# A change to a kernel

A Trainium2 kernel in Tile. Each change is traced through the code before it is run; then its result is given, and at the end why.

## The inputs

From the reference program:

~~~python
D_MODEL = 1024
BATCH = 1
SEQ = 1024
DEPTH = 2
CHUNK = 64
N_A_LAYERS = DEPTH // 2
N_B_LAYERS = DEPTH - N_A_LAYERS
GMLP_BLOCK = 128
GMLP_WIDTH = D_MODEL
GMLP_GROUPS = 8
GMLP_GROUP_DIM = GMLP_WIDTH // GMLP_GROUPS
N_HEADS = 16
HEAD_DIM = D_MODEL // N_HEADS
LEFT_CHUNKS = 8
BAND = (LEFT_CHUNKS + 1) * CHUNK
PAD = LEFT_CHUNKS * CHUNK
REL_CLIP = 128
REL_SIZE = 2 * REL_CLIP + 1
D_FF = ((8 * D_MODEL // 3 + 127) // 128) * 128
CONV_WIDTH = 3
EPS = 1e-6
NEG_INF = -1e30
kernel_name = "hybrid_gmlp_chunkattn_yoco_convffn"
_drawn_inputs = setup_inputs
def setup_inputs(seed: int = 0) -> dict:
    key = jax.random.key(seed)
    ks = jax.random.split(key, 20)
    nrm = lambda k, shape, s: jax.random.normal(k, shape, jnp.float32) * s
    gain = lambda k, shape: 1.0 + nrm(k, shape, 0.02)
    HD = N_HEADS * HEAD_DIM
    return {
        "x": nrm(ks[0], (BATCH, SEQ, D_MODEL), 1.0),
        "a_norm_g": gain(ks[1], (N_A_LAYERS, D_MODEL)),
        "a_w_in": nrm(ks[2], (N_A_LAYERS, D_MODEL, 2 * GMLP_WIDTH), D_MODEL ** -0.5),
        "a_v_norm_g": gain(ks[3], (N_A_LAYERS, GMLP_WIDTH)),
        "a_w_s": nrm(ks[4], (N_A_LAYERS, GMLP_GROUPS, GMLP_BLOCK, GMLP_BLOCK), GMLP_BLOCK ** -0.5),
        "a_b_s": 1.0 + nrm(ks[5], (N_A_LAYERS, GMLP_GROUPS, GMLP_BLOCK), 0.01),
        "a_w_out": nrm(ks[6], (N_A_LAYERS, GMLP_WIDTH, D_MODEL), GMLP_WIDTH ** -0.5),
        "kv_norm_g": gain(ks[7], (D_MODEL,)),
        "w_kv": nrm(ks[8], (D_MODEL, 2 * HD), D_MODEL ** -0.5),
        "b_norm_g": gain(ks[9], (N_B_LAYERS, D_MODEL)),
        "b_w_q": nrm(ks[10], (N_B_LAYERS, D_MODEL, HD), D_MODEL ** -0.5),
        "b_rel_bias": nrm(ks[11], (N_B_LAYERS, N_HEADS, REL_SIZE), 0.5),
        "b_w_o": nrm(ks[12], (N_B_LAYERS, HD, D_MODEL), HD ** -0.5),
        "f_norm_g": gain(ks[13], (DEPTH, D_MODEL)),
        "f_w_in": nrm(ks[14], (DEPTH, D_MODEL, 2 * D_FF), D_MODEL ** -0.5),
        "f_conv_w": nrm(ks[15], (DEPTH, CONV_WIDTH, 2 * D_FF), CONV_WIDTH ** -0.5),
        "f_conv_b": nrm(ks[16], (DEPTH, 2 * D_FF), 0.01),
        "f_w_down": nrm(ks[17], (DEPTH, D_FF, D_MODEL), D_FF ** -0.5),
        "final_norm_g": gain(ks[18], (D_MODEL,)),
    }
def setup_inputs(seed=0):
    import zlib
    import numpy as np
    out = dict(_drawn_inputs(seed))
    spreads = {}
    factors = {'a_norm_g': 2.825,
     'a_v_norm_g': 6.2,
     'a_b_s': 8.0,
     'kv_norm_g': 8.0,
     'b_norm_g': 8.0,
     'f_norm_g': 3.267,
     'f_conv_b': 6.822,
     'final_norm_g': 8.412,
     'b_rel_bias': 3.492}
    for name, (base, spread) in spreads.items():
        noise = np.random.default_rng([zlib.crc32(name.encode()), seed]).standard_normal(out[name].shape)
        drawn = base * np.exp(spread * noise) if base else spread * noise
        out[name] = __import__('jax').numpy.asarray(drawn.astype(out[name].dtype))
    for name, factor in factors.items():
        out[name] = (out[name] * factor).astype(out[name].dtype)
    return out
~~~

## The kernel

This version passes the check below. Parts that the changes do not touch are left out, as marked.

~~~python
from contextlib import ExitStack
from itertools import chain, cycle
import numpy as np
import concourse.bass as bass
import concourse.tile as tile
from concourse import mybir
from concourse._compat import with_exitstack
F32 = mybir.dt.float32
F32R = mybir.dt.float32r
AF = mybir.ActivationFunctionType
ALU = mybir.AluOpType
AX = mybir.AxisListType
PSUM = bass.MemoryType.PSUM
DRAM = bass.MemoryType.DRAM
P = 128
T = 1024
D = 1024
H = 512
KD = D // P
NB = T // P
FF = 2816
# ... lines 22 to 28 stand in the diff
C_AG, C_VG, C_KVG, C_BG, C_FG = 0, 8, 16, 24, 32
C_CW = 48
C_CB = C_CW + 2 * 3 * 2 * NF
C_B256 = C_CB + 2 * 2 * NF
C_N = C_B256 + NH
def f32(ap):
    return ap.bitcast(F32)
@with_exitstack
def trunk(ctx: ExitStack, tc: tile.TileContext, x, a_win, a_wv, a_wst, a_bs, a_wout, w_kv, w_q, w_o,
          f_win, f_wdown, bias, cst, consts, fgain, out):
    nc = tc.nc
    V, S, G = nc.vector, nc.scalar, nc.gpsimd
    ctx.enter_context(tc.manual_schedule(engines={mybir.EngineType.PE}))
    clock, pending, inside = [0.0], [], [False]
    behind = {}
    def tick(n=H):
        clock[0] += max(n / 2400, 0.107) + 0.0025
        if inside[0]:
            return
        inside[0] = True
        while pending and pending[0][0] <= clock[0]:
            pending.pop(0)[2]()
        inside[0] = False
    def put_off(us, fn):
        pending.append((clock[0] + us, len(pending), fn))
        pending.sort(key=lambda e: e[0])
    def catch_up():
        while pending:
            pending.pop(0)[2]()
    cp = ctx.enter_context(tc.tile_pool(name="cp", bufs=1))
    yp = ctx.enter_context(tc.tile_pool(name="yp", bufs=16))
    wp = ctx.enter_context(tc.tile_pool(name="wp", bufs=4))
    dp = ctx.enter_context(tc.tile_pool(name="dp", bufs=1, space=DRAM))
    psum = {}
    def open_psum(n, bufs, small=4):
        psum["ctx"], psum["n"] = ExitStack(), n
        psum["a"] = psum["ctx"].enter_context(tc.tile_pool(name="pj", bufs=bufs, space=PSUM, reuse_waits="tile"))
        open_small(small)
    def open_small(bufs=4):
        psum["s"] = psum["ctx"].enter_context(tc.tile_pool(name="sm", bufs=bufs, space=PSUM, reuse_waits="tile"))
    raws = {}
    def open_raw(bufs):
        raws["ctx"] = ExitStack()
        raws["p"] = raws["ctx"].enter_context(tc.tile_pool(name="wr", bufs=bufs, reuse_waits="tile"))
    def new_raw(shape, name="raw"):
        return raws["p"].tile(shape, F32, tag="raw", name=name)
    def open_places():
        psum["ctx"], psum["turn"] = ExitStack(), ExitStack()
        psum["up"], psum["gate"] = [None] * 2, [None] * 2
        for i, ctx, side in ((0, "ctx", "right"), (1, "turn", "left")):
            pool = psum[ctx].enter_context(tc.tile_pool(name=f"pl{i}", bufs=1, space=PSUM, side=side, reuse_waits="tile"))
# ... lines 80 to 86 left out
    def psS(name):
        if "banks" in psum:
            return next(psum["banks"])
        return psum["s"].tile([P, H], F32, tag="ps", name=name)
    cc = cp.tile([P, C_N], F32, name="cc")
    ident = cp.tile([P, P], F32, name="ident")
# ... lines 93 to 95 left out
    nc.scalar.dma_start(cc, cst)
    G.memset(ones, 1.0)
    ones_r = cp.tile([P, P], F32R, name="ones_r")
    S.copy(ones_r, ones)
    G.memset(mhalf, -0.5)
    def col(c):
        return cc[:, c:c + 1]
    def split(hi, lo, src, eng=V):
        behind[S] = S.copy(hi, src)
        return eng.tensor_tensor(lo, src, f32(hi), op=ALU.subtract)
    class Halves:
        def __init__(self, tiles):
            self.tiles = [t.rearrange("p (k c) -> p k c", c=P) for t in tiles]
        def __getitem__(self, i):
# ... lines 110 to 123 stand in the diff
        for i in range(2):
            split(*ws[i], raw.rearrange("p k c -> p (k c)")[:, halves[i]], lo if lo and i else V)
        return tuple(Halves(t) for t in zip(*ws))
    def proj(ps, w, xs):
        for _ in products(ps, w, xs, range(KD), KD - 1):
            pass
    def products(ps, w, xs, ks, last, first=0):
        wh, wl = w
        n = ps.shape[1]
        for k in ks:
            while xs[k] is None:
                pending.pop(0)[2]()
            nc.tensor.matmul(ps, wh[:, k, :], xs[k][0], start=k == first, stop=False)
            tick(n)
            yield
            nc.tensor.matmul(ps, wl[:, k, :], xs[k][0], start=False, stop=False)
            tick(n)
            yield
        for k in ks:
            nc.tensor.matmul(ps, wh[:, k, :], xs[k][1], start=False, stop=k == last)
            tick(n)
            yield
    halves = [slice(0, H), slice(H, T)]
    def rstd_of(sums, n, pool):
        v = pool.tile([P, NB], F32, tag="st", name="st")
        r = pool.tile([P, NB], F32, tag="st", name="st")
        behind["mean"] = V.tensor_scalar(v[:, :n], sums, 1.0 / D, EPS, op0=ALU.mult, op1=ALU.add)
        behind[G] = G.tensor_tensor(r[:, :n], v[:, :n], mhalf[:, :n], op=ALU.pow)
# ... lines 152 to 160 left out
        rr = pool.tile([P, NB], F32R, tag="st", name="rr")
# ... lines 162 to 170 left out
    def square_sum(acc, h, m, pool, cs=slice(0, H), apart=False, eng=(2,)):
        if m < 2:
            acc.append(pool.tile([P, H], F32, tag="acc", name="acc", bufs=accs[0]))
# ... lines 174 to 182 left out
        (G if m in eng else V).tensor_tensor(a, a, sq, op=ALU.add)
        if m == KD - 2 and not (apart and cs.start):
            V.tensor_tensor(a, a, acc[1][:, cs], op=ALU.add)
    def rstd_rows(acc, pool, then, cs=slice(0, H)):
# ... lines 187 to 195 left out
    def new_y():
        return yp.tile([P, H], F32R, tag="yh", name="yh"), yp.tile([P, H], F32R, tag="yl", name="yl")
    class Row:
        def __init__(self, parts):
            self.parts = parts
# ... lines 201 to 206 left out
    def norm(h, acc, t, X):
        def scale(r):
            bc = spread(r, npl, S)
            def tile_k(k):
                y = h[k][:, halves[t]]
                V.tensor_tensor(y, y, bc, op=ALU.mult)
                X[f"B{1 + k // 4}{1 + t}"][k % 4] = b = new_y()
                split(*b, y, V if k % 2 else G)
            def sums(k):
                (y11, y12), (y21, y22) = [[h[i][:, hs] for hs in halves] for i in (k, k + 4)]
                V.tensor_tensor(y11, y12, y11, op=ALU.subtract)
                V.tensor_tensor(y12, y22, y12, op=ALU.subtract)
                V.tensor_tensor(y22, y22, y11, op=ALU.subtract)
                G.tensor_tensor(y21, y21, y22, op=ALU.subtract)
            for i in range(KD):
                put_off(0.9 * i, lambda k=(i + 4 * t) % KD: tile_k(k))
            if t:
                for k in range(4):
                    put_off(7.5 + 2.2 * k, lambda k=k: sums(k))
        put_off(9.0 if t else 8.5, lambda: rstd_rows(acc, npl, lambda r: put_off(2.9 if t else 6.0, lambda: scale(r))))
    LEFT = {1: "A11", 2: "A12", 3: "S4", 4: "A22", 5: "S1", 6: "S2", 7: "S3"}
    RIGHT = {1: "B11", 2: "B21", 3: "B22", 4: "T4", 5: "T1", 6: "T2", 7: "T3"}
# ... lines 229 to 231 left out
    def new_t():
        return tuple(tpool["p"].tile([P, H], F32R, tag=n, name=n) for n in ("th", "tl"))
    def norm_first(h, acc, gain, X, waits=(4.0, 6.0), lo=None):
# ... lines 235 to 243 left out
        put_off(waits[0], lambda: rstd_rows(acc, npl, lambda r: put_off(waits[1], lambda: scale(r))))
    def norm_second(h, acc, gain, X, wait=3.6):
        def scale(r):
# ... lines 247 to 249 left out
            def part(n, k, new, y, eng=V):
                X[n][k] = b = new()
                split(*b, y, eng)
            def row(work, parts):
                for k, fn in enumerate(work):
                    fn(k)
                    if k:
                        parts(k - 1)
                parts(len(work) - 1)
# ... lines 259 to 276 left out
        put_off(wait, lambda: rstd_rows(acc, npl, lambda r: put_off(3.2, lambda: scale(r))))
# ... lines 278 to 297 left out
    h_ctx = ExitStack()
    hp = h_ctx.enter_context(tc.tile_pool(name="hp", bufs=1, side="right", reuse_waits="tile"))
    npool_ctx = ExitStack()
    npl = npool_ctx.enter_context(tc.tile_pool(name="npl", bufs=3, side="right", reuse_waits="tile"))
    h_all, h = new_h(hp)
    hsave = [dp.tile([KD, P, T], F32, name=f"hsave{i}") for i in range(3)]
# ... lines 304 to 308 left out
    X = new_x()
    accs[0] = 3
    a_ctx, v_ctx, u_ctx = ExitStack(), ExitStack(), ExitStack()
    a1 = a_ctx.enter_context(tc.tile_pool(name="a1", bufs=1, reuse_waits="tile"))
    a2 = a_ctx.enter_context(tc.tile_pool(name="a2", bufs=2, reuse_waits="tile"))
    cw = v_ctx.enter_context(tc.tile_pool(name="cw", bufs=7, reuse_waits="tile"))
    a8 = v_ctx.enter_context(tc.tile_pool(name="a8", bufs=8, reuse_waits="tile"))
    ax = v_ctx.enter_context(tc.tile_pool(name="ax", bufs=2, reuse_waits="tile"))
    ws = a1.tile([P, KD, 2 * P], F32R, name="ws")
    bsb = a1.tile([P, KD, P], F32, name="bsb")
    ys = [[None] * KD, [None] * KD]
# ... lines 320 to 322 left out
        def __init__(self, t):
            self.t, self.held = t, None
            self.st = a2.tile([P, 4], F32, tag="xst", name="xst")
            self.st2 = a2.tile([P, 4, 2], F32, tag="xst2", name="xst2")
            self.vst = a2.tile([P, 4, 2], F32, tag="vst", name="vst")
            self.vms = a2.tile([P, 4], F32, tag="vms", name="vms")
            self.xs = [[None] * 2 for _ in range(4)]
# ... lines 330 to 370 left out
        def norm(self):
            V.tensor_reduce(self.vms, self.vst, axis=AX.X, op=ALU.add)
            vr[self.t] = rstd_of(self.vms, 4, npl)
    class Columns:
        def __init__(self, c):
            self.cs, self.w, self.raw = halves[c], [None] * KD, {}
        def load(self, k, raw=None):
# ... lines 378 to 380 left out
        def split(self, k, lo=V):
            self.w[k] = new_w() if k == KD - 1 else tuple(cw.tile([P, H], F32R, tag=n, name=n) for n in ("ch", "cl"))
            split(*self.w[k], self.raw[k], lo)
    def by_tile(ps, t, n, c, ks=range(KD)):
# ... lines 385 to 391 left out
        for _ in range(n):
# ... lines 393 to 402 left out
    todo = []
# ... lines 404 to 467 left out
    a3 = u_ctx.enter_context(tc.tile_pool(name="a3", bufs=2, reuse_waits="tile"))
# ... lines 469 to 492 left out
        rows = [a3.tile([P, T], F32, tag="sr", name="sr") for _ in range(2)]
# ... lines 494 to 524 left out
    def out_a(after):
        psum["ctx"], psum["turn"] = ExitStack(), ExitStack()
        bank = {}
        for b, ctx, side in (("b", "ctx", "right"), ("a", "turn", "left")):
            pool = psum[ctx].enter_context(tc.tile_pool(name=f"po{b}", bufs=1, space=PSUM, side=side, reuse_waits="tile"))
            bank[b] = [pool.tile([P, H], F32, tag=f"o{i}", name="ops") for i in range(4)]
        with tc.tile_pool(name="dxa", bufs=4, reuse_waits="tile") as dx, \
                tc.tile_pool(name="dua", bufs=2, side="right", reuse_waits="tile") as du:
# ... lines 533 to 536 left out
            places = cycle([new_raw] * 4 + [lambda shape: dx.tile(shape, F32, tag="raw", name="raw")] * 4)
# ... lines 538 to 571 left out
                    s1[m] = du.tile([P, H], F32, tag="s1", name="s1", bufs=4)
# ... lines 573 to 610 left out
    def ffn(l, X):
        gs = {n: dp.tile([P, NP, H], F32, name=f"g{n}{l}") for n in RIGHT.values()}
        ds = {f"S{i}": dp.tile([P, NP, H], F32, name=f"dS{i}{l}") for i in range(1, 5)}
# ... lines 614 to 617 left out
        tpool["p"] = left.enter_context(tc.tile_pool(name=f"tp{l}", bufs=12, reuse_waits="tile"))
        f = {"a": left.enter_context(tc.tile_pool(name=f"fa{l}", bufs=4, reuse_waits="tile"))}
# ... lines 620 to 622 left out
        def open_right():
            catch_up()
            npool_ctx.close()
            f["S"] = right.enter_context(tc.tile_pool(name=f"fS{l}", bufs=4, side="right", reuse_waits="tile"))
# ... lines 627 to 637 left out
        def load(j):
            raw = [new_raw([P, KD, P]) for _ in range(2)]
# ... lines 640 to 643 left out
        def make():
# ... lines 645 to 655 left out
            src = block_sum(blocks[j], p if x else LEFT[p], lambda: f["S"].tile([P, H], F32, tag="S", name="S"), V)
# ... lines 657 to 664 left out
        def conv(j, part):
            src, c = state[j]["ps"][part], part * NF + j
            cw = C_CW + (l * 3) * 2 * NF + c
            state[j]["a"][part] = a = f["a"].tile([P, T], F32, tag="a", name="a")
# ... lines 669 to 686 left out
        def down_sums(q):
            rows = [next(rings["d"]) for _ in range(2)]
# ... lines 689 to 694 left out
        for n, (j, p, x) in enumerate(steps):
# ... lines 696 to 699 left out
            st = state[j]
# ... lines 701 to 743 left out
    def down(l, gs, ds, hold, after, aside={}):
        wd = f_wdown[l].rearrange("(q e p) c -> p q e c", e=2, p=P)
        with tc.tile_pool(name=f"dx{l}", bufs=4, reuse_waits="tile") as dx, \
                tc.tile_pool(name=f"du{l}", bufs=2, side="right", reuse_waits="tile") as du, ExitStack() as entry:
# ... lines 748 to 750 left out
            ready, raw, sets = [], {}, [0]
            end = 4 if l else 1
            def load(p, q):
                n = min(2, NP - q)
                g, d = (dx.tile([P, 2, H], F32, tag="raw", name="raw") if (sets[0] % 4 >= 2) != (sets[0] >= 20) else new_raw([P, 2, H])
                        for _ in range(2))
                sets[0] += 1
                src = {1: wd[:, q:q + n, 0, halves[0]], 2: wd[:, q:q + n, 1, halves[0]],
# ... lines 759 to 764 left out
            def make():
# ... lines 766 to 773 left out
                for parts, src in ((w, d), (x, g)):
                    with tc.issue_after(order[S].ins) if S in order else ExitStack(), \
                            tc.issue_after(order[V].ins):
                        order[V] = split(*parts, src)
                    order[S] = behind[S]
                ready.append((w, x))
            order = {V: behind["turn"]}
            s1, acc = [None] * 4, [[], []]
            def whole(p, m, ps, cs=slice(0, H), sums=None):
                (h11, h12), (h21, h22) = ([h[i][:, hs] for hs in halves] for i in (m, m + 4))
                if p == 1:
                    s1[m] = du.tile([P, H], F32, tag="s1", name="s1", bufs=4)
                    S.copy(s1[m], ps)
                    return
                if p in (6, 7):
# ... lines 789 to 795 stand in the diff
                behind["h"] = V.tensor_tensor(x, ps[:, cs], x, op=ALU.add)
                if not l:
                    (nc.scalar if t else nc.sync).dma_start(hsave[1][m + 4 * (p in (5, 4)), :, halves[t]], x)
                square_sum(sums or acc[t], x, k, npl, cs, bool(sums))
            accs[0] = 4
            bank = {b: [psum[n][i][:, hs] for hs in halves for n in ("up", "gate")] for i, b in enumerate("ab")}
            for n, (p, q) in enumerate(steps):
                while len(ready) < min(n + 4, len(steps)):
                    make()
                if n in range(8, 24, 2):
                    k = n // 2 - 4
                    for hs in halves:
                        nc.sync.dma_start(h[k][:, hs], hold[k, :, hs])
# ... lines 809 to 825 left out
                if n == len(steps) - end and l:
                    for cs in (slice(0, H // 2), slice(H // 2, H)):
                        sums = list(acc[1])
                        for m in range(4):
                            whole(p, m, tiles(m, range(n, n + end), cs), cs, sums)
                        after(1, sums, cs)
                    continue
                for m in range(4):
                    tiles(m, [n])
                ready[n] = True
                if q < NP - 1:
                    continue
                for m in range(4):
                    whole(p, m, bank[b][m])
                if p == 4:
                    del psum["banks"]
                    psum["turn"].close()
                    open_small()
# ... lines 844 to 851 stand in the diff
        hp = h_ctx.enter_context(tc.tile_pool(name="hb", bufs=1, side="right", reuse_waits="tile"))
        h_all, h = new_h(hp)
        open_n(l)
    def open_n(l):
        nonlocal npool_ctx, npl
        npool_ctx = ExitStack()
        npl = npool_ctx.enter_context(tc.tile_pool(name=f"nd{l}", bufs=3, side="right", reuse_waits="tile"))
    gs, ds = ffn(0, X)
    open_n(0)
    vd = [dp.tile([NB, P, D], F32, name=f"v{n}") for n in ("hi", "lo")]
    va = {f"S{i}": dp.tile([4, P, H], F32, name=f"vA{i}") for i in range(1, 5)}
    X = {n: [None] * 4 for n in ("B11", "B21", "B12", "B22")}
    def value_rows(n, k, width=KD):
        return w_kv[KD + n:KD + n + width, :, k, :].rearrange("m p c -> p m c")
    def value_sums(k):
        rows = [vs.tile([P, T], F32, tag="vr", name="vr") for _ in range(2)]
# ... lines 868 to 887 stand in the diff
            w = wv[p, k] = tuple(vw.tile([P, H], F32R, tag=n, name=n) for n in ("vwh", "vwl"))
            n = LEFT[p]
            if n in va:
                nc.sync.dma_start(raw, va[n][k])
                split(*w, raw)
                return
            i, k = 4 * int(n[1]) - 4, k + 4 * int(n[2]) - 4
            nc.sync.dma_start(raw.rearrange("p (m c) -> p m c", c=P), value_rows(i, k, 4))
            c = col(C_KVG + k)
            S.activation(w[0], raw, AF.Copy, scale=c)
            V.scalar_tensor_tensor(w[1], raw, c, f32(w[0]), op0=ALU.mult, op1=ALU.subtract)
        def operand(p, m):
            n, ms = RIGHT[p], slice(m * P, (m + 1) * P)
            if n in X:
                return [tuple(a[:, ms] for a in X[n][k]) for k in range(4)]
            return [tuple(a[:, k, :] for a in xt[p, m]) for k in range(4)]
# ... lines 904 to 907 left out
        def out(n, t, m, src, eng=V):
            hi, lo = (npl.tile([P, H], F32R, tag="acc", name=a, bufs=4) for a in ("vh", "vl"))
# ... lines 910 to 916 left out
        def whole(p, m, ps):
# ... lines 918 to 921 left out
            elif p == 3:
                V.tensor_tensor(x[m], ps, s1[m], op=ALU.add)
            elif p == 6:
                V.tensor_tensor(x[m], ps, x[m], op=ALU.add)
            elif p == 7:
                V.tensor_tensor(s1[m], ps, s1[m], op=ALU.add)
            elif p == 5:
                out(1, 1, m, added(ps, s1[m]), G)
                out(0, 1, m, added(ps, x[m]))
            else:
                out(1, 0, m, added(ps, s1[m]))
        todo = [(p, k) for p in order for k in range(4)]
        steps = [(p, m) for p in order for m in range(4)]
# ... lines 935 to 941 stand in the diff
            if n + 2 < len(steps):
                tee(*steps[n + 2])
            if p not in (2, 7):
                bank[m] = psA("v")
            while RIGHT[p] in X and None in X[RIGHT[p]] or RIGHT[p] in TEES and (p, m) not in xt:
                pending.pop(0)[2]()
            for k, (xh, xl) in enumerate(operand(p, m)):
                wh, wl = wv[p, k]
                for i, (a, b) in enumerate(((xh, wh), (xh, wl), (xl, wh))):
                    nc.tensor.matmul(bank[m], a, b, start=p not in (2, 7) and k == i == 0, stop=k == 3 and i == 2,
# ... lines 952 to 985 stand in the diff
            for hs in halves:
# ... lines 987 to 1025 stand in the diff
    def psO(name):
        return psum["a"].tile([P, H], F32, tag="po", name=name)
    def psP(name):
        return psum["a"].tile([P, H], F32, tag="pr", name=name)
    def load_o(k, t, pool=None, at=None):
        os_[t][k] = oh, ol = at or (tuple(pool.tile([P, H], F32R, tag=n, name=n, bufs=KD - 2) for n in ("oh", "ol")) if pool
                                    else new_y())
        nc.sync.dma_start(f32(oh), osave[0, k, :, halves[t]])
        behind["o"] = nc.sync.dma_start(f32(ol), osave[1, k, :, halves[t]])
    hr = {}
    with tc.tile_pool(name="b1", bufs=1, reuse_waits="tile") as b1, \
            tc.tile_pool(name="b2", bufs=2, reuse_waits="tile") as b2, \
            tc.tile_pool(name="b3", bufs=3, reuse_waits="tile") as b3:
# ... lines 1039 to 1046 stand in the diff
        def heads():
            order = [(p, what) for p in range(1, KD) for what in "qk"]
            w = w1["q"]
            for n, (p, what) in enumerate(order):
                nw = w1["k"] if n == 0 else weights(*order[n + 1]) if n + 1 < len(order) else None
                for t in range(2):
                    yield from operand(p, what, w, t)
                w = nw
        def stage_v(hd):
# ... lines 1056 to 1094 stand in the diff
                self.hd, self.c, self.bt, self.done = hd, hd % 2, bt, done
                self.po = [None, None]
                self.p = {}
            def score(self, kb):
                c, bt = self.c, self.bt
                nq = min(5, NB - kb)
                n2 = min(2, nq)
                ks = slice(kb * P, (kb + 1) * P)
                q0 = kb * P
                pf = b3.tile([P, 5 * P], F32, tag="p", name="p")
                n2 *= P
                n = nq * P
                def product(a, b):
# ... lines 1108 to 1145 left out
        class Pair:
            def __init__(self, p):
                self.p = p
                self.o, self.den = [None, None], [None, None]
            def done(self, c, t, po):
                own, oth = rows[c]
                if c == 0:
                    self.o[t] = b2.tile([P, H], F32, tag="o", name="o")
                    self.den[t] = b2.tile([P, H], F32, tag="den", name="den")
                p = self.p
                if p < LAST:
                    row = slice(oth.start, oth.start + 1)
# ... lines 1158 to 1164 left out
                o, den = self.o[t], self.den[t]
# ... lines 1166 to 1170 left out
                def piece(i):
                    cs = slice(i * P, (i + 1) * P)
# ... lines 1173 to 1179 left out
                def turned():
# ... lines 1181 to 1186 left out
                    put_off(waits[1], scale)
                def scale():
# ... lines 1189 to 1195 left out
                    put_off(2.5 if p < LAST - 1 else 0, store)
                def store():
                    nc.sync.dma_start(osave[0, p, :, halves[t]], f32(oh))
                    nc.sync.dma_start(osave[1, p, :, halves[t]], f32(ol))
                if p == LAST:
                    for i in range(4):
                        put_off(0, lambda i=i: piece(i))
                    return
                waits = (8.0, 8.0) if stays else (9.0, 9.0 if p < LAST - 1 else 6.5)
                few = b2.tile([P, 8], F32, tag="few", name="few")
                nc.sync.dma_start(few.rearrange("p (c a) -> p c a", c=2), dens[p][t][0].rearrange("c (p a) -> p c a", a=4))
                put_off(waits[0], turned)
        open_psum(H, 2)
# ... lines 1209 to 1228 stand in the diff
        def load_hr(i):
            place = f32(bt.tile([P, T], F32R, tag=("thi", "tlo")[i % 2], name="hr"))
            for j in range(2):
                hr[2 * i + j] = place[:, halves[j]]
# ... lines 1233 to 1249 stand in the diff
            else:
                n = 4 + (s % 4 == 3)
            if s == ends:
                for _ in fill:
                    pass
                for k in range(LAST - 2):
# ... lines 1256 to 1262 stand in the diff
                m = loads[s]
# ... lines 1264 to 1281 stand in the diff
            for _ in range(n // 2):
                next(fill, None)
# ... lines 1284 to 1291 stand in the diff
            for _ in range(n - n // 2):
                next(fill, None)
            if mx:
                for b in end.get(i, ()):
# ... lines 1296 to 1323 stand in the diff
                            nc.sync.dma_start(h[k][:, halves[1]], hsave[1][k, :, halves[1]])
                else:
                    ps = psP("wo")
                    proj(ps, ws[m], os_[t])
                add = V.tensor_tensor(h[m][:, halves[t]], ps, h[m][:, halves[1]] if t else hr[m], op=ALU.add)
                if m == 5:
                    behind["res"] = add
                nc.sync.dma_start(hsave[2][m, :, halves[t]], h[m][:, halves[t]])
# ... lines 1332 to 1337 stand in the diff
    def back(n, i, j):
        ps = psS("fin")
        c0 = n * H + i * P
        for k in range(4):
            nc.tensor.transpose(ps[:, k * P:(k + 1) * P], h[4 * j + k][:, c0:c0 + P], ident)
            tick(0)
        return ps
    def store(n, i, j, o, queue=nc.sync):
        queue.dma_start(out[n * H + i * P:n * H + (i + 1) * P, halves[j]], o)
    def new_o():
        return yp.tile([P, H], F32, tag="yh", name="o")
    gained = []
    def final(n, acc, cs=slice(0, H)):
# ... lines 1351 to 1355 left out
        def rows(r, i, j):
# ... lines 1357 to 1360 left out
        def gain(i):
# ... lines 1362 to 1376 left out
    gs, ds = ffn(1, X)
# ... lines 1378 to 1410 left out
    ], axis=1)
# ... lines 1412 to 1428 left out
def kernel(**inputs):
# ... lines 1430 to 1433 left out
    for name, a in arrays_of(inputs).items():
        a = np.ascontiguousarray(a)
        arrays[f"in_{name}"] = a
        args.append(nc.dram_tensor(f"in_{name}", a.shape, mybir.dt.from_np(a.dtype), kind="ExternalInput").ap())
    args.append(nc.dram_tensor("out_0", (T, D), F32, kind="ExternalOutput").ap())
# ... lines 1439 to 1442 left out
~~~

## The check

Each version is built for the chip and then run in the instruction-level simulator with its race detector on. The run must end, and the outputs must be finite and agree with the reference within bounds. A version can fail by a data race, a semaphore race, a deadlock, NaN or inf, wrong values, a read of memory that it has not written, or a refusal by the build. The simulator fills memory that was never written with NaN and refuses most reads of bytes that still belong to an earlier tile. Tile gives a tile its slot at its first write; tiles of one tag take their slots in the order in which the code first writes them, while other ready work may be reordered; a deadlock over slots is found when the kernel is built.

## Change 1, to the kernel above

~~~diff
--- before.py
+++ after.py
@@ -22,7 +22,7 @@
 NF = FF // P
 NP = NF // 2
 NH = 16
-START = 75
+START = 50
 LAG = 2
 EPS = 1e-6
 NEG = -1e30
@@ -110,14 +110,14 @@
             return self.tiles[i[1] // 4][i[0], i[1] % 4, i[2]]
     def new_w():
         return wp.tile([P, H], F32R, tag="whi", name="whi"), wp.tile([P, H], F32R, tag="wlo", name="wlo")
-    def load_w(src, gain=None, pool=None, new=None, lo=None, raw=None):
+    def load_w(src, gain=None, pool=None, new=None, lo=None, raw=None, at=None):
         raw = new_raw([P, KD, P]) if raw is None else raw
         nc.sync.dma_start(raw, src)
         if gain is not None:
             with tc.issue_after(behind[G].ins):
                 G.tensor_tensor(raw, raw, cc[:, gain:gain + KD].unsqueeze(2).broadcast_to([P, KD, P]), op=ALU.mult)
-        if pool:
-            w = tuple(pool.tile([P, T], F32R, tag=n, name=n).rearrange("p (k c) -> p k c", c=P) for n in ("whi", "wlo"))
+        if at:
+            w = tuple(a.rearrange("p (k c) -> p k c", c=P) for a in at)
             split(*w, raw, lo or V)
             return w
         ws = [(new or new_w)() for _ in range(2)]
@@ -789,7 +789,7 @@
                     u = du.tile([P, H], F32, tag="u", name="u")
                     V.tensor_tensor(u, ps, s1[m], op=ALU.add)
                     for x in ((h12,) if p == 6 else (h21, h22)):
-                        G.tensor_tensor(x, x, u, op=ALU.add)
+                        behind["adds"] = G.tensor_tensor(x, x, u, op=ALU.add)
                     return
                 x, t, k = {2: (h11, 0, m), 5: (h22, 1, m), 4: (h21, 0, m + 4), 3: (h12, 1, m + 4)}[p]
                 x = x[:, cs]
@@ -844,8 +844,7 @@
                 if p in (4, 3):
                     after(int(p == 3), acc[int(p == 3)])
         accs[0] = 2
-        if l:
-            raws["ctx"].close()
+        raws["ctx"].close()
     def open_h(l):
         nonlocal h_ctx, h_all, h
         h_ctx = ExitStack()
@@ -868,20 +867,23 @@
         for j in range(2):
             nc.sync.dma_start(rows[j].rearrange("p (m c) -> p m c", c=P), value_rows(0, k + 4 * j))
             c = C_KVG + k + 4 * j
-            G.tensor_tensor(rows[j], rows[j], cc[:, c:c + 1].broadcast_to([P, T]), op=ALU.mult)
+            with tc.issue_after(behind["adds"].ins):
+                G.tensor_tensor(rows[j], rows[j], cc[:, c:c + 1].broadcast_to([P, T]), op=ALU.mult)
         A = {f"A{n + 1}{j + 1}": rows[j][:, halves[n]] for n in range(2) for j in range(2)}
         for n in va:
             nc.sync.dma_start(va[n][k], block_sum(A, n, lambda: vs.tile([P, H], F32, tag="vS", name="vS", bufs=8), G))
     with tc.tile_pool(name="vs", bufs=4, side="right", reuse_waits="tile") as vs:
-        down(0, gs, ds, hsave[0], lambda t, acc: norm(h, acc, t, X), {28 + 9 * k: lambda k=k: value_sums(k) for k in range(4)})
+        down(0, gs, ds, hsave[0], lambda t, acc: norm(h, acc, t, X), {46 + 7 * k: lambda k=k: value_sums(k) for k in range(4)})
     close_psum()
     def weights(p, what, raw=None):
         return load_w(w_q[p] if what == "q" else w_kv[p], C_BG if what == "q" else C_KVG, raw=raw)
     TEES = {"T1": (0, 0), "T2": (1, 1), "T3": (0, 1), "T4": (1, 0)}
     def values():
         order = (1, 2, 3, 6, 7, 5, 4)
-        pairs = [new_raw([P, 2, H]) for _ in range(4)]
-        s1, x = ([r[:, j, :] for r in pairs] for j in range(2))
+        pairs = [new_raw([P, 2, H]) for _ in range(2)]
+        s1 = [r[:, j, :] for r in pairs for j in range(2)]
+        x4 = vx.tile([P, 4, H], F32, tag="x", name="x", bufs=1)
+        x = [x4[:, m, :] for m in range(4)]
         bank, wv, xt = [None] * 4, {}, {}
         def weight(p, k):
             raw = vx.tile([P, H], F32, tag="raw", name="raw")
@@ -935,7 +937,7 @@
         for _ in range(4):
             weight(*todo.pop(0))
         for n, (p, m) in enumerate(steps):
-            if p in (2, 6) and m == 0:
+            if p in (2, 6, 4) and m == 0:
                 yield
             if todo:
                 weight(*todo.pop(0))
@@ -952,34 +954,12 @@
                                      skip_group_check=True)
                     tick()
             whole(p, m, bank[m])
-    open_psum(H, 4, 2)
-    hold_ctx = ExitStack()
-    hold = hold_ctx.enter_context(tc.tile_pool(name="qk", bufs=2, space=PSUM, reuse_waits="tile"))
-    ys = [X["B11"], X["B12"]]
-    with tc.tile_pool(name="vt", bufs=4, reuse_waits="tile") as vt, tc.tile_pool(name="vx", bufs=5, reuse_waits="tile") as vx, \
-            tc.tile_pool(name="vw", bufs=8, reuse_waits="tile") as vw:
-        raw2 = [vx.tile([P, KD, P], F32, tag="w", name="raw", bufs=1) for _ in range(1)][0]
-        w2 = {what: weights(0, what, raw2) for what in "qk"}
-        ps2 = {(what, 0): hold.tile([P, H], F32, tag="q", name="qk") for what in "qk"}
-        for t, _ in enumerate(values()):
-            ys[t] = X["B11"] + X["B21"] if t == 0 else X["B12"] + X["B22"]
-            for what in "qk":
-                if t:
-                    ps2[what, 1] = psS("qk")
-                proj(ps2[what, t], w2[what], ys[t])
-        w1 = {what: weights(1, what, raw2) for what in "qk"}
-        catch_up()
-    raws["ctx"].close()
-    npool_ctx.close()
-    h_ctx.close()
+    rows = [(slice(0, 64), slice(64, P)), (slice(64, P), slice(0, 64))]
+    b0_ctx, bt_ctx = ExitStack(), ExitStack()
     open_raw(3)
-    osave = dp.tile([2, KD, P, T], F32, name="osave")
-    dens = [[[dp.tile([2, H], F32, name=f"{n}{p}{t}") for n in ("den", "rden")] for t in range(2)] for p in range(KD - 1)]
-    rows = [(slice(0, 64), slice(64, P)), (slice(64, P), slice(0, 64))]
-    bt_ctx, b0_ctx = ExitStack(), ExitStack()
-    bt = bt_ctx.enter_context(tc.tile_pool(name="bt", bufs=3, reuse_waits="tile"))
     b0 = b0_ctx.enter_context(tc.tile_pool(name="b0", bufs=1, reuse_waits="tile"))
     QE, QS, KM, KS = ([b0.tile([P, T], F32R, name=f"{n}0")] for n in ("qe", "qs", "km", "ks"))
+    mr0 = b0.tile([NB, P], F32R, name="mr0")
     def constant_rows(c, places):
         oth = rows[c][1]
         for tl, off in ((QE[c], P), (KM[c], P + T)):
@@ -987,39 +967,100 @@
                 e = places()
                 nc.sync.dma_start(e[oth], consts[oth, off + hs.start:off + hs.stop])
                 S.copy(tl[oth, hs], e[oth])
-    parts = {}
-    def operand(p, what, w, t):
-        hs = halves[t]
-        if t == 0:
-            parts[p, what] = [bt.tile([P, T], F32R, tag=f"t{n}", name=f"t{n}") for n in ("hi", "lo")]
-        hi, lo = parts[p, what]
-        if p == 0:
-            ps = ps2[what, t]
+    parts = {(0, what): [dp.tile([P, T], F32, name=f"{what}0{n}") for n in ("hi", "lo")] for what in "qk"}
+    def part(what, hi, lo, ps):
+        if what == "q":
+            S.mul(hi, ps, 0.125)
+            V.scalar_tensor_tensor(lo, ps, 0.125, f32(hi), op0=ALU.mult, op1=ALU.subtract)
         else:
-            ps = psP("qkv")
-            yield from products(ps, w, ys[t], range(KD), LAST)
-        if what == "q":
-            S.mul(hi[:, hs], ps, 0.125)
-            V.scalar_tensor_tensor(lo[:, hs], ps, 0.125, f32(hi[:, hs]), op0=ALU.mult, op1=ALU.subtract)
-        else:
-            S.copy(hi[:, hs], ps)
-            V.tensor_tensor(lo[:, hs], ps, f32(hi[:, hs]), op=ALU.subtract)
-    def stage(hd, cs):
+            S.copy(hi, ps)
+            V.tensor_tensor(lo, ps, f32(hi), op=ALU.subtract)
+    def stage(hd, cs, what="mes"):
         p, c = divmod(hd, 2)
         own, oth = rows[c]
         q, k = parts[p, "q"], parts[p, "k"]
-        G.memset(f32(QE[c][own.stop % P:own.stop % P + 1, cs]), 0.0)
-        for dst, src in ((KM[c][own], k[0]), (QE[c][own], q[0]), (QS[c][own], q[0]), (QS[c][oth], q[1]),
-                         (KS[c][own], k[1]), (KS[c][oth], k[0])):
-            nc.sync.dma_start(f32(dst[:, cs]), f32(src[own, cs]))
-    def first(what, t):
-        for _ in operand(0, what, None, t):
-            pass
-    for t in range(2):
-        for what in "qk":
-            first(what, t)
-        stage(0, halves[t])
-    hold_ctx.close()
+        if "e" in what:
+            G.memset(f32(QE[c][own.stop % P:own.stop % P + 1, cs]), 0.0)
+        for n, dst, src in (("m", KM[c][own], k[0]), ("e", QE[c][own], q[0]), ("s", QS[c][own], q[0]), ("s", QS[c][oth], q[1]),
+                            ("s", KS[c][own], k[1]), ("s", KS[c][oth], k[0])):
+            if n in what:
+                src = src[own, cs]
+                nc.sync.dma_start(f32(dst[:, cs]), src if src.dtype == F32 else f32(src))
+    class Max:
+        def __init__(self, hd, bt, ma, mb, mr, junk):
+            self.hd, self.c, self.bt, self.ma, self.mb, self.mr, self.junk = hd, hd % 2, bt, ma, mb, mr, junk
+        def block(self, b):
+            c, bt, ma, mb = self.c, self.bt, self.ma, self.mb
+            q = QE[c][:, b * P:(b + 1) * P]
+            n2 = 1 if b == 0 else 2
+            k0 = max(b - 4, 0)
+            ps = psS("mx")[:, 0:n2 * P]
+            nc.tensor.matmul(ps, q, KM[c][:, (b + 1 - n2) * P:(b + 1) * P], start=True, stop=True)
+            tick(ps.shape[1])
+            V.tensor_tensor_reduce(self.junk()[:, :n2 * P], ps, bt[:, (2 - n2) * P:2 * P], 1.0, -3e38, op0=ALU.add, op1=ALU.max,
+                                   accum_out=mb[:, b:b + 1])
+            if b >= 2:
+                ps = psS("mx")[:, 0:(b - 1 - k0) * P]
+                nc.tensor.matmul(ps, q, KM[c][:, k0 * P:(b - 1) * P], start=True, stop=True)
+                tick(ps.shape[1])
+                V.reduce_max(ma[:, b:b + 1], ps, axis=AX.X)
+            if b == NB - 1:
+                V.scalar_tensor_tensor(mb[:, 2:], ma[:, 2:], col(C_B256 + self.hd), mb[:, 2:], op0=ALU.add, op1=ALU.max)
+        def row(self):
+            row = 64 if self.c == 0 else 0
+            ps = psS("mr")
+            nc.tensor.transpose(ps[0:NB, 0:P], self.mb, ident)
+            tick(0)
+            mr = self.mr()
+            S.copy(mr, ps[0:NB, 0:P])
+            behind["row"] = nc.sync.dma_start(f32(QE[self.c][row:row + 1, :]), f32(mr))
+    def load_bias(n, hd, tile):
+        nc.sync.dma_start(tile, bias[hd][:, 2 * P * n:2 * P * (n + 1)])
+        return tile
+    open_psum(H, 4)
+    with tc.tile_pool(name="vt", bufs=3, reuse_waits="tile") as vt, tc.tile_pool(name="vx", bufs=3, reuse_waits="tile") as vx, \
+            tc.tile_pool(name="vw", bufs=6, reuse_waits="tile") as vw:
+        w2 = {what: weights(0, what) for what in "qk"}
+        put_off(8.0, lambda: constant_rows(0, lambda: npl.tile([P, H], F32, tag="f", name="e")))
+        ys = [None] * 2
+        def first_max():
+            place = h_all[1, 1]
+            mx = Max(0, load_bias(1, 0, place[:, 0, 0:2 * P]), place[:, 1, 0:NB], place[:, 1, NB:2 * NB], lambda: mr0,
+                     lambda: place[:, 2, 0:2 * P])
+            for b in range(NB):
+                put_off(3.0 + 1.4 * b, lambda b=b: mx.block(b))
+            put_off(16.0, mx.row)
+        for t, _ in enumerate(values()):
+            if t == 2:
+                for hs in halves:
+                    stage(0, hs, "s")
+                continue
+            ys[t] = X["B11"] + X["B21"] if t == 0 else X["B12"] + X["B22"]
+            for what in "qk":
+                ps = psS("qk")
+                proj(ps, w2[what], ys[t])
+                both = [npl.tile([P, H], F32R, tag="acc", name=f"{what}{n}", bufs=4) for n in ("hi", "lo")]
+                part(what, *both, ps)
+                for d, a in zip(parts[0, what], both):
+                    nc.sync.dma_start(d[:, halves[t]], f32(a))
+            stage(0, halves[t], "me")
+            if t:
+                raw1 = new_raw([P, KD, P])
+                w1 = {what: weights(1, what, raw1) for what in "qk"}
+                put_off(12.0, first_max)
+        catch_up()
+    npool_ctx.close()
+    h_ctx.close()
+    osave = dp.tile([2, KD, P, T], F32, name="osave")
+    dens = [[[dp.tile([2, H], F32, name=f"{n}{p}{t}") for n in ("den", "rden")] for t in range(2)] for p in range(KD - 1)]
+    bt = bt_ctx.enter_context(tc.tile_pool(name="bt", bufs=3, reuse_waits="tile"))
+    def operand(p, what, w, t):
+        hs = halves[t]
+        ps = psP("qkv")
+        yield from products(ps, w, ys[t], range(KD), LAST)
+        if t == 0:
+            parts[p, what] = [bt.tile([P, T], F32R, tag=f"t{n}", name=f"t{n}") for n in ("hi", "lo")]
+        part(what, *(a[:, hs] for a in parts[p, what]), ps)
     close_psum()
     LAST = KD - 1
     os_ = [[None] * KD, [None] * KD]
@@ -1039,8 +1080,8 @@
         for place, n in ((QE, "qe"), (QS, "qs"), (KM, "km"), (KS, "ks")):
             place.append(b1.tile([P, T], F32R, name=f"{n}1"))
         VH, VL = ([b1.tile([P, NB, P], F32R, name=f"{n}{c}") for c in range(2)] for n in ("vh", "vl"))
+        put_off(7.0, lambda: constant_rows(1, lambda: b2.tile([P, H], F32, tag="o", name="e")))
         for c in range(2):
-            constant_rows(c, lambda: b2.tile([P, H], F32, tag="o", name="e"))
             oth = rows[c][1]
             G.memset(f32(VH[c][:, :, oth]), 1.0)
             G.memset(f32(VL[c][:, :, oth]), 0.0)
@@ -1056,39 +1097,12 @@
             for dst, a in zip((VH, VL), vd):
                 nc.sync.dma_start(f32(dst[hd % 2][:, :, rows[hd % 2][0]]),
                                   a[:, :, hd * 64:(hd + 1) * 64].rearrange("b p c -> p b c"))
-        class Max:
-            def __init__(self, hd):
-                self.hd, self.c = hd, hd % 2
-                self.bt = b2.tile([P, 512], F32, tag="bias", name="bias")
-                behind["bias"] = nc.sync.dma_start(self.bt, bias[hd])
-                self.ma = b2.tile([P, NB], F32, tag="ma", name="ma")
-                self.mb = b2.tile([P, NB], F32, tag="mb", name="mb")
-            def block(self, b):
-                c, bt, ma, mb = self.c, self.bt, self.ma, self.mb
-                q = QE[c][:, b * P:(b + 1) * P]
-                n2 = 1 if b == 0 else 2
-                k0 = max(b - 4, 0)
-                ps = psS("mx")[:, 0:n2 * P]
-                nc.tensor.matmul(ps, q, KM[c][:, (b + 1 - n2) * P:(b + 1) * P], start=True, stop=True)
-                tick(ps.shape[1])
-                junk = b1.tile([P, 2 * P], F32, tag="junk", name="junk")
-                V.tensor_tensor_reduce(junk[:, :n2 * P], ps, bt[:, 512 - n2 * P:512], 1.0, -3e38, op0=ALU.add, op1=ALU.max,
-                                       accum_out=mb[:, b:b + 1])
-                if b >= 2:
-                    ps = psS("mx")[:, 0:(b - 1 - k0) * P]
-                    nc.tensor.matmul(ps, q, KM[c][:, k0 * P:(b - 1) * P], start=True, stop=True)
-                    tick(ps.shape[1])
-                    V.reduce_max(ma[:, b:b + 1], ps, axis=AX.X)
-                if b == NB - 1:
-                    V.scalar_tensor_tensor(mb[:, 2:], ma[:, 2:], col(C_B256 + self.hd), mb[:, 2:], op0=ALU.add, op1=ALU.max)
-            def row(self):
-                row = 64 if self.c == 0 else 0
-                ps = psS("mr")
-                nc.tensor.transpose(ps[0:NB, 0:P], self.mb, ident)
-                tick(0)
-                mr = b2.tile([NB, P], F32R, tag="mr", name="mr")
-                S.copy(mr, ps[0:NB, 0:P])
-                behind["row"] = nc.sync.dma_start(f32(QE[self.c][row:row + 1, :]), f32(mr))
+        def new_max(hd):
+            st = [b2.tile([P, NB], F32, tag=n, name=n) for n in ("ma", "mb")]
+            return Max(hd, bm.pop(hd), *st, lambda: b2.tile([NB, P], F32R, tag="mr", name="mr", bufs=1),
+                       lambda: b1.tile([P, 2 * P], F32, tag="junk", name="junk"))
+        def new_bias(n, hd):
+            return load_bias(n, hd, b2.tile([P, 2 * P], F32, tag=f"bias{n}", name="bias"))
         marks = [None] * 3
         class Head:
             def __init__(self, hd, bt, done):
@@ -1209,20 +1223,17 @@
         for hs in halves:
             stage(1, hs)
         stage_v(0)
-        mx = Max(0)
-        for b in range(NB):
-            put_off(6.5 + 0.8 * b, lambda b=b: mx.block(b))
-        put_off(14.0, mx.row)
+        bs, bm = {0: new_bias(0, 0)}, {1: new_bias(1, 1)}
         fill = heads()
         early = 0
         while pending or early < START:
             next(fill)
             early += 1
         def output(todo):
-            for m, ks, bank in todo:
+            for m, ks, bank, aside in todo:
                 ps = bank("wo")
-                yield from products(ps, ws[m], os_[0], ks, ks[-1] if ks[-1] < LAST - 1 else None, ks[0])
-                if ks[-1] < LAST - 1:
+                yield from products(ps, ws[m], os_[0], ks, ks[-1] if aside else None, ks[0])
+                if aside:
                     V.tensor_tensor(hr[m], ps, hr[m], op=ALU.add)
                 else:
                     outs[m] = ps
@@ -1233,17 +1244,17 @@
                 with tc.issue_after(behind["row"].ins):
                     nc.sync.dma_start(hr[2 * i + j], hsave[1][2 * i + j, :, halves[0]])
         outs, head, waiting, ws = {}, None, [], {}
-        loads = {100: 2, 102: 3, 106: 4, 109: 5, 112: 0, 116: 1}
+        loads = {100: 2, 102: 3, 106: 4, 109: 5, 112: 0, 115: 1, 118: 6, 122: 7}
         left = 2 * 6 * KD * LAST - early
         ends = 13 * NB
-        mid, end = {2: (1,), 3: (3,), 4: (5,), 5: (7,)}, {1: (0,), 2: (2,), 3: (4,), 4: (6,)}
+        mid, end = {1: (1,), 2: (3,), 3: (5,), 4: (7,)}, {0: (0,), 1: (2,), 2: (4,), 3: (6,)}
         for s in range(NH * NB):
             hd, i = divmod(s, NB)
             p, c = divmod(hd, 2)
             if i == 0:
                 if c == 0:
                     pair = Pair(p)
-                head = Head(hd, mx.bt, pair.done)
+                head = Head(hd, bs.pop(hd), pair.done)
                 mx = None
             if s < ends:
                 n = left * (s + 1) // ends - left * s // ends
@@ -1256,7 +1267,8 @@
                     load_o(k, 0)
                 for i2 in (1, 2):
                     load_hr(i2)
-                fill = output([(m, range(LAST - 2), psP) for m in (2, 3, 4, 5)] + [(m, range(LAST), psP) for m in (0, 1)])
+                fill = output([(m, range(LAST - 2), psP, True) for m in (2, 3, 4, 5)] +
+                              [(m, range(LAST), psP, False) for m in (0, 1)])
             if s == ends + 6:
                 load_o(LAST - 2, 0)
             if s in loads:
@@ -1264,18 +1276,21 @@
                 with ExitStack() as after:
                     for ins in marks:
                         after.enter_context(tc.issue_after(ins.ins))
-                    ws[m] = load_w(w_o[m], new=None if s < ends else new_y)
+                    ws[m] = load_w(w_o[m], new=None if s < ends else new_y, at=None if m < 6 else (QE[0], KM[0]) if m == 7 else
+                                   [bt.tile([P, T], F32R, tag=n, name=n) for n in ("thi", "tlo")])
             if s == NH * NB - 6:
                 for i2 in (0, 3):
                     load_hr(i2)
             head.score(i)
             waiting.append((head, i))
             if i == 0 and hd + 1 < NH:
-                mx = Max(hd + 1)
+                mx = new_max(hd + 1)
                 if hd:
-                    with tc.issue_after(behind["bias"].ins):
-                        stage(hd + 1, halves[1])
+                    stage(hd + 1, halves[1])
             if i == LAG + 1 and hd + 1 < NH:
+                bs[hd + 1] = new_bias(0, hd + 1)
+                if hd + 2 < NH:
+                    bm[hd + 2] = new_bias(1, hd + 2)
                 stage_v(hd + 1)
             if i == 6 and hd + 2 < NH:
                 stage(hd + 2, halves[0])
@@ -1284,8 +1299,8 @@
             if hd + 1 < NH:
                 for b in mid.get(i, ()):
                     mx.block(b)
-                if i == (6 if p < LAST - 1 else 5):
-                    put_off(0.5 if p < LAST - 1 else 2.0, mx.row)
+                if i == 5:
+                    put_off(0.5, mx.row)
             if len(waiting) > LAG:
                 h0, b = waiting.pop(0)
                 h0.value(b)
@@ -1296,28 +1311,27 @@
                     mx.block(b)
         for _ in fill:
             pass
-        fill = output([(m, range(LAST - 2, LAST), psS) for m in (2, 3, 4, 5)])
+        two = range(LAST - 2, LAST)
+        fill = output([(7, range(LAST), psS, True), *((m, two, psS, False) for m in (2, 3, 4)), (6, range(LAST), psO, False),
+                       (5, two, psS, False)])
         for h0, b in waiting:
-            for _ in range(12):
+            for _ in range(14):
                 next(fill)
             h0.value(b)
         for _ in fill:
             pass
         catch_up()
-    b0_ctx.close()
     open_h("b")
     X = new_x()
     with tc.tile_pool(name="wo", bufs=2, reuse_waits="tile") as wop:
-        ws = [ws[m] for m in range(6)] + [load_w(w_o[m], pool=wop) for m in range(6, KD)]
-        both = [bt.tile([P, T], F32R, tag=n, name=n) for n in ("thi", "tlo")]
         for k in range(KD):
-            load_o(k, 1, wop, [a[:, halves[k]] for a in both] if k < 2 else None)
+            load_o(k, 1, wop, [(QS, KS)[k][0][:, hs] for hs in halves] if k < 2 else None)
         for t in range(2):
             acc = []
             for m in range(KD):
-                if t == 0 and m < len(outs):
-                    ps = outs[m]
-                    for _ in products(ps, ws[m], os_[0], [LAST], LAST):
+                if t == 0:
+                    ps = outs.get(m) or psP("wo")
+                    for _ in products(ps, ws[m], os_[0], [LAST], LAST, 0 if m in outs else LAST):
                         pass
                     if m == 5:
                         for k in range(KD):
@@ -1332,6 +1346,7 @@
                 square_sum(acc, h[m][:, halves[t]], m, npl)
             (norm_second if t else norm_first)(h, acc, C_FG + KD, X)
     bt_ctx.close()
+    b0_ctx.close()
     raws["ctx"].close()
     close_psum()
     fg = []
~~~

### Trace

1. The hunks, in order.
- `START` goes from 75 to 50; it sets `early` and `left`.
- `load_w` gains `at`, which replaces the `pool` branch.
- `behind["adds"]` records a GpSimd add in `down`.
- `raws["ctx"].close()` now runs for both layers.
- `value_sums` gets `issue_after(behind["adds"])`; the aside steps become 46, 53, 60, 67.
- `values`: 2 raw pairs for `s1`, a new tag "x" in `vx`, and a third yield at p=4.
- `open_raw(3)` and `b0` move before `values`; `mr0` is new.
- `parts[0,*]` move to DRAM; `stage` takes `what`; `Max` moves up with a 256-column bias.
- PSUM `hold` is removed; the small pool has 4 banks; `vt`/`vx`/`vw` bufs become 3/3/6.
- `constant_rows(0)` uses `npl` tag "f"; q/k parts use `npl` tag "acc"; `first_max` uses `h_all[1, 1]`.
- `operand` makes its `bt` tiles after the products.
- `constant_rows(1)` is put off by 7; tags `bias0` and `bias1` are new; `mr` has bufs=1.
- `output` takes `aside`; loads 118 and 122 go into `bt` and `QE[0]`/`KM[0]`; `mid` and `end` shift by one.
- The tail fill and the output loop change; `os_[1]` k=0,1 go into `QS[0]`/`KS[0]`; `b0_ctx` closes later.

2. `behind["adds"]`: is it set before step 46? With NP=11 there are probably 6 steps per product, or 11; the lines that build `steps` are left out. The old last key, 55, needs more than 42 steps, which points to 7×11=77. If p=6 is the fourth product, as in `values`, it ends at n=43, before 46. The order in `down` is not printed. The edge only fixes issue order on GpSimd.

3. Raw slots, tag "raw", bufs 3. Writes come in code order:
- `weights(0,"q")` takes slot 1 and `weights(0,"k")` takes slot 2; both are released after their splits.
- The two `s1` pairs are first written at p=1 and held until `out(1, 0, m, added(ps, s1[m]))` at p=4.
- `raw1` is written at t=1, the yield before p=6. It takes the slot that the two pairs leave free and is freed after its splits.
- The peak is three tiles, which equals bufs.

4. `wp` slots, bufs 4 per tag. Each weight takes 2, so `w2` takes 4. `w1` is now written at t=1, after the last `proj(ps, w2[what], ys[t])` in the code. Those matmuls come earlier in the manual PE order, so the wait resolves. For their `wp` slots, the splits of `w1` wait only on PE work already issued.

5. `vw` bufs 6. Four weights are made first, then one per step.
- At step (1,0) the fifth is written, and at (1,1) the sixth.
- At (1,2) the seventh, `wv[2,2]`, needs the slot of `wv[1,0]`. That tile is read by the matmuls of (1,3), which come later in the code.
- (1,3) needs `wv[1,*]`, `X["B11"]` and `psA`, none of which waits on `wv[2,2]`.
- Only PE is in `manual_schedule`, so ScalarE and VectorE may run the ready `whole` work first.
- `wv[2,2]` is first needed at (2,0), after (1,3).
- Meanwhile the raws for (2,2), (2,3) and (3,0) fill the 3 `vx` slots, and they clear after (1,3).
No cycle forms on the printed lines.

6. `vt` bufs 3, with `tee` two steps ahead: the tiles for n, n+1 and n+2 are live, which is 3. The lines of `tee` are left out.

7. Tags in `npl`. "acc" with bufs=4 and [P,H] F32R matches `out`. Two q parts and two k parts are freed by their DRAM stores. Tag "f" for `e` is [P,H] F32; other users of "f" are not printed. Pending norm work could hold one such tile, but each `e` lives for only one DMA and one copy.

8. Staging of head 0.
- DRAM `parts[0]` half t is written at trip t, then `stage(0, halves[t], "me")` reads the hi parts of that half.
- "s" runs at t=2 and reads both halves, which are written by then.
- Tile tracks these DRAM tiles, which matters because the Trainium skill, "DMA: Bandwidth & Descriptors", says that sharing a queue does not order two DMAs.
- `stage(1, hs)` reads rows 64:128 of the same DRAM tiles; the dtype test skips the bitcast.
- Row 64 of `QE[0]` is written by `constant_rows(0)` and by the memset. The constants are due 8 µs after being put off, while the q/k projections alone are 48 matmuls at 0.216, about 10 µs. So the constants come before the memset of half 0.

9. Bias indices. The old `bt[:, 512 - n2*P:512]` is bias columns 384:512 or 256:512. The new tile n=1 holds columns 256:512, and `(2 - n2)*P:2*P` gives the same columns. `Head` now gets columns 0:256. `score` uses `n2 = min(2, nq)` blocks, at most 256 columns, but its slice is left out.
- Slots: `bm[1]` is made at the start; at hd=0, i=0 it is popped.
- At i=3, `bs[1]` and `bm[2]` are made; at hd=14, `bs[15]` is made and no `bm`.
- No key is missing, and at most 2 tiles are live per tag.

10. `first_max` writes into `h_all[1, 1]`. Is it dead, and does the shape fit?
- By the indexing it is `y22` for k=4..7, shape [P,4,H], last used by `sums` and by the tees.
- `TEES` maps "T2" to (1,1). T2 serves p=6, and `first_max` runs 12 µs after the yield before p=6.
- A step is 12 matmuls, about 2.6 µs. `tee` runs two steps ahead, so tee(6,0) and tee(6,1) come before the yield, and tee(6,2) and tee(6,3) come within about 5 µs after it.
- All four precede 12 µs in code order, so the overwrite follows the reads.
- p=7, 5 and 4 use (0,1), (0,0) and (1,0).
- `ma` columns 0:2 are never read, and `mb` is written for b=0..7 by 12.8 µs, before the row at 16.
- `new_h` and `tee` are not printed.

11. The `Max` shift. Block 4 now runs at the end of i=2 and reads half 1 of head hd+1, staged at i=0. Blocks 0 to 3 read half 0, staged at i=6 of the earlier head. Block 7 runs at i=4 and the row after i=5. For head 1, block 0 runs at s=0 and needs `constant_rows(1)`; `while pending` drains that first. The constants now come after the memset of `QE[1]` row 0 from `stage(1)`, so row 0 holds the constant during the max. That row is later overwritten by `row`. A nonzero constant would only shift the max; the value in `consts` is not printed.

12. Pace of the fill. `left` = 672−50 = 622 over 104 steps, about 6 per step. Pair 1 needs 192 matmuls. `stage(2, halves[0])` at s=6 needs k1 at t=0, finished at 144. By then the count is 50+36 = 86, short of 144. So i==6 of hd=0 would raise a missing key if `early` were 50.

13. Correction to step 12. Each `products` call is 24 matmuls, so a pair is 96 (672/7).
- k1 t=0 ends at 72, and its part is made on call 73. At s=6 the count is at least 85.
- k1 t=1 ends at 96, against 50+47 = 97 before s=8. Call 97 emits the part, just in time.
- Pair 2, half 0 needs 169 at s=22: 50+131 = 181. Half 1 needs 193 at s=24: 50+143 = 193.
- Pair 7, half 1 is staged at s=104, after the drain.
- A larger `early` scales the same way: the margin is zero but met.

14. Tail.
- `QE[0]` and `KM[0]` are last read by head 14 (s≤119); the load at 122 follows.
- Tag "thi" at s=118 rotates among 3 slots with `hr` tiles i=2 and i=0. Pair-7 parts are freed after s=112.
- "thi" holds hr2, `ws[6]` hi and hr0, which is 3; "tlo" holds hr1, `ws[6]` lo and hr3, which is 3.
- `psS`: m=7 is freed by its add, then 2, 3, 4 and 5 hold 4 banks. m=6 takes a "po" slot once one is freed.
- m=7 at t=0 starts a new group with first=LAST on top of `hr[7]`.
- `os_[0][6]` availability and the deferred `psS` users are left out.

15. Weighing. No printed line gives a certain fault. Slots close exactly at their limits, and the SBUF total with `b0` opened early cannot be formed. The riskiest new access is the overwrite of `h_all[1, 1]`, closed by `put_off(12.0, first_max)` following the last T2 tee. Next come the zero-margin staging and a possible deadlock or lack of space at build. The forecast is a pass.

Verdict before the run: it passes the check (chance of passing: 62 in 100).

### Result

The version read memory that it had not written, or went out of bounds.

~~~text
RuntimeError: Attempt to read data for sbuf tensor thi_11520 (id: 2059) accessed memory that's potentially conflicting with
  - thi_10617 (line 1062, id: 1911)
~~~

## Why change 1 failed

Another version passed the same check. Against the failing version:

~~~diff
--- before.py
+++ after.py
@@ -22,7 +22,7 @@
 NF = FF // P
 NP = NF // 2
 NH = 16
-START = 50
+START = 56
 LAG = 2
 EPS = 1e-6
 NEG = -1e30
~~~

`stage(hd + 1, halves[1])` copies the k parts of pair p at s = 16p − 8, before that step's `next(fill)` calls. `products` yields after each matmul, so `part(...)` for k, t=1 is emitted only on call 96p + 1. The calls made before step s number `early + left*s//ends`.

With `START = 50`, `left` is 622. At s = 8, 24, 40, 56, 72, 88 the counts are 97, 193, 289, 384, 480, 576, against needs of 97, 193, 289, 385, 481, 577.

At s = 56 the DMA from `k[0]` therefore precedes the write of its columns 512:1024 in code order. The tile already holds its slot through half 0, so those bytes still belong to an earlier "thi". The pair in the message is likely pair 4's k-hi and an earlier part tile. The rule comes from the check and the message: most reads of bytes still owned by an earlier tile are refused, and this one was.

`START = 56` gives 103, 198, 292, 387, 482, 577. This cures the order, with zero margin at s = 88. The original `START = 75` protected the same lines, with 396, 488 and 580 for pairs 4 to 6.

By the code, a chip would be harmed too (not run): heads 8, 10 and 12 would take the bytes of an earlier part tile in place of keys 512:1024.

The trace in hindsight. Step 13 found the right constraint but stopped too early. It checked pairs 1, 2 and 7, then closed with "A larger `early` scales the same way: the margin is zero but met." It assumed that equality at pairs 1 and 2 holds for pairs 3 to 6.

The printed `n = left * (s + 1) // ends - left * s // ends` shows otherwise. The pace is 622/104 calls per step, about 95.7 per 16 steps, while each pair needs 96. A zero margin must therefore turn negative. One more division, 50 + 622·56//104 = 384 against a need of 385, would have shown it.

Step 15 then ranked the staging below the `h_all[1, 1]` overwrite, which also stands in the passing version. Step 12's count at s=6 should be 85, not 86, as step 13 has it. Step 12's 192 matmuls per pair and its 144 are false too; step 13 corrects them to 96 and 72. Step 15's "No printed line gives a certain fault" is false, since the printed pace and `stage` lines give one at s = 56.

To carry over. When a change alters the head start or pace of a generator that is interleaved with its consumers, compare the floor-divided call count with the need at every consumer trip. A zero margin on early trips fails later when the pace is below the need per period.
